# A change to a kernel

A Trainium2 kernel in raw Bass. Each change is traced through the code before it is run; then its result is given, and at the end why.

## The inputs

From the reference program:

~~~python
D_MODEL = 1024
BATCH = 1
SEQ = 256
DEPTH = 2
N_MEM = 256
EPS = 1e-6
A_WIDTH = 512
CONV_WIDTH = 3
POOL_WINDOWS = (2, 4, 8, 16)
POOL_GROUP = 128
B_WIDTH = 512
C_HEADS = 8
C_LATENT = 128
C_HEAD_DIM = 64
IDX_HEADS = 8
IDX_DIM = 64
DSA_TOPK_MAX = 256
Q_BLOCK = 128
REL_BUCKETS = 32
REL_MAX_DIST = 128
D_HEADS = 4
D_KEY = 128
D_VAL = 128
CHUNK = 64
X_HEADS = 4
X_HEAD_DIM = 256
N_KEYS = 128
N_EXPERTS = 16384
PEER_HEADS = 8
PEER_QDIM = 256
PEER_HALF = 128
PEER_TOPK = 16
PEER_BLOCK = 128
EVEN_SPLITS = (512, 512, 512, 512)
ODD_SPLITS = (1024, 128, 512, 64, 8, 512, 512, 512, 512)
EVEN_IN = 2048
ODD_IN = 3784
MIX_WIDTH = 1024
BLOCK = 128
MLA_HEADS = 8
MLA_Q_LORA = 256
MLA_KV_LORA = 128
MLA_NOPE = 64
MLA_ROPE = 32
MLA_V = 64
ROPE_BASE = 10000.0
DIL_HEADS = 8
DIL_HEAD_DIM = 64
DIL_PATTERNS = ((128, 1), (512, 4), (2048, 16))
SWA_Q_HEADS = 16
SWA_KV_HEADS = 2
SWA_HEAD_DIM = 64
SWA_WINDOW = 128
D_FF = -(-8 * D_MODEL // (3 * 256)) * 256
N_ODD = DEPTH // 2
def setup_inputs(seed=0):
    out = dict(first_inputs(seed))
    for name, value in second_inputs(seed + 1).items():
        if name != "x":
            out[name + "_2"] = value
    return out
def setup_inputs(seed=0):
    import zlib
    import numpy as np
    out = dict(_drawn_inputs(seed))
    spreads = {}
    factors = {'even_pool_scale': 2.901,
     'odd_kv_norm': 8.0,
     'odd_hg_norm': 6.684,
     'mem_norm': 5.988,
     'xattn_norm': 7.456,
     'peer_norm': 4.487,
     'e_q_norm_2': 7.498,
     'e_kv_norm_2': 4.002,
     'ffn_norm_2': 2.745,
     'o_sinks_2': 3.558}
    for name, (base, spread) in spreads.items():
        noise = np.random.default_rng([zlib.crc32(name.encode()), seed]).standard_normal(out[name].shape)
        drawn = base * np.exp(spread * noise) if base else spread * noise
        out[name] = __import__('jax').numpy.asarray(drawn.astype(out[name].dtype))
    for name, factor in factors.items():
        out[name] = (out[name] * factor).astype(out[name].dtype)
    return out
~~~

## The kernel

This version passes the check below. Parts that the changes do not touch are left out, as marked.

~~~python
from contextlib import ExitStack
import concourse.bass as bass
from concourse import mybir
import numpy as np
P = 128
T = 256
NT = T // P
D = 1024
DC = D // P
EPS = 1e-6
BLK = 1024
SLOTS = 2
NBUF = 4
BANKS = 4
ALL_BANKS = 8
FAR = -3.0e38
GONE = -3.3e38
HIGH = 3.3e38
NEG = -1.0e30
N_KEYS = 128
# ... lines 21 to 73 left out
def plan_groups():
# ... lines 75 to 94 left out
        for tt in range(NT):
# ... lines 96 to 119 left out
    def peer(l):
# ... lines 121 to 135 left out
        for tt in range(NT):
# ... lines 137 to 177 left out
    for tt in range(NT):
# ... lines 179 to 200 left out
    for half in range(2):
# ... lines 202 to 221 left out
    for tt in range(NT):
# ... lines 223 to 234 left out
    for tt in range(NT):
# ... lines 236 to 253 left out
    for tt in range(NT):
# ... lines 255 to 262 left out
def build_stacks(nc, x, mem, vecs, cst, w_stream, iw_w, sinks, rel_bias, c_cnt, c_neg, c_masks, c_bucket,
                 c_rope, c_dil, c_swa, out):
    groups, blocks = plan_groups()
    NO = {key: n for n, (key, _) in enumerate(groups)}
    BNO = {key: n for n, (key, _) in enumerate(blocks)}
    reader = ["dve" if r == "both" else r for _, r in groups]
    both_no = {key: n for n, key in enumerate(key for key, r in groups if r == "both")}
    assert len(NO) == len(groups) and len(BNO) == len(blocks)
    seen, rank = {"act": 0, "dve": 0}, []
    for r in reader:
        seen[r] += 1
        rank.append(seen[r])
# ... lines 275 to 281 stand in the diff
        holder[turn] = n
        turn = (turn + 1) % ALL_BANKS
    with ExitStack() as ctx:
        def sb(name, shape, dt=F32):
            return ctx.enter_context(nc.sbuf_tensor(name, shape, dt))
        def sem(name):
            return ctx.enter_context(nc.semaphore(name))
        def stage(*wanted):
            with ExitStack() as scope:
                held = [scope.enter_context(nc.sbuf_tensor(name, [P] + list(shape), dt)) for name, shape, dt in wanted]
                return [t[tuple([slice(None)] * (len(w[1]) + 1))] for t, w in zip(held, wanted)]
# ... lines 293 to 299 stand in the diff
            ("att_before", [ATT0], F32), ("att_L", [DEEP, 258], F32), ("att_P", [DEEP, 258], F32),
            ("att_PT", [DEEP, 256], F32), ("att_O", [2, 1024], F32), ("att_gap", [32], F32),
            ("att_OTH", [8, 256], F32R), ("att_OTL", [8, 256], F32R))
        ev_pv, ev_u, ev_c, ev_b, ev_cu, ev_z, ev_s0, ev_s1, ev_s2, ev_s3, ev_pool, ev_cnt, ycat, _, poolH, poolL, \
            ycatH, ycatL, mem_raw = stage(
# ... lines 305 to 311 left out
        _, rel_bucket, rel_rows = stage(("rel_before", [MEM0 - 1024], F32), ("rel_bucket", [512], F32),
                                        ("rel_rows", [512], F32))
        x_k, x_v, x_q = stage(("x_k", [8, 256], F32), ("x_v", [2, 1024], F32), ("x_q", [8, 256], F32))
        pr_qH, pr_qL, _, pr_s, pr_w, pr_v, pr_i, pr_if, pr_c, pr_cw, pr_eq, pr_m, x1_k, x1_v = stage(
# ... lines 316 to 320 left out
        _, pr_hH, pr_hL = stage(("pr_h_before", [8240], F32), ("pr_hH", [DC, T], F32R), ("pr_hL", [DC, T], F32R))
        _, od_hH, od_hL = stage(("od_h_before", [8752], F32), ("od_hH", [DC, T], F32R), ("od_hL", [DC, T], F32R))
        _, od_rels = stage(("od_rels_before", [12848], F32), ("od_rels", [16, T], F32))
# ... lines 324 to 341 left out
        ml_cq, ml_ckv, ml_kr, ml_qB, ml_vB, _, ml_nH, ml_nL, ml_q, ml_k, ml_vA, ml_rope, ml_t, ml_neg, \
            ml_dil, ml_nf = stage(
# ... lines 344 to 349 left out
        _, ml_kB, ml_roots = stage(("ml_before", [MEM0], F32), ("ml_kB", [2, 4, 256], F32), ("ml_roots", [3, 256], F32))
        sw_q, sw_k, sw_v, sw_bias, sw_own = stage(
            ("sw_q", [8, 256], F32), ("sw_k", [2, 256], F32), ("sw_v", [2, 128], F32), ("sw_bias", [32, 256], F32),
            ("sw_own", [2, 128], F32))
        ff_s, ff_f, ff_g, ff_u, _, ff_aH, ff_aL = stage(
            ("ff_s", [2, 256], F32), ("ff_f", [2, 256], F32), ("ff_g", [2, 256], F32), ("ff_u", [2, 256], F32),
            ("ff_gap", [48], F32), ("ff_aH", [FC, 256], F32R), ("ff_aL", [FC, 256], F32R))
# ... lines 357 to 368 stand in the diff
        vec = sb("vec", [P, NVEC])
        con = sb("con", [P, NCST])
        iww = sb("iww", [P, DC, 8])
        rb = sb("rb", [32, 8])
        slotT = sb("slotT", [P, 3, T])
        eps = small[:, 80:81]
        lbv = sb("lbv", [P, 24])
        psum = [ctx.enter_context(nc.psum_tensor(f"bank{i}", [P, 512], F32)) for i in range(ALL_BANKS)]
        psacc = psum[BANKS:]
# ... lines 378 to 383 left out
        FULL = slice(None)
        hn, memn, pr_q, wgt = (hnH, hnL), (memH, memL), (pr_qH, pr_qL), (wgtH, wgtL)
        ident, ones, iota = con[:, 0:128], con[:, 128:256], con[:, 256:384]
# ... lines 387 to 393 left out
        group_done = sem("group_done")
        read_by = {"act": sem("read_by_act"), "dve": sem("read_by_dve")}
        bank_high = sem("bank_high")
        slot_in = [sem(f"slot_in{i}") for i in range(SLOTS)]
        w_high, w_low = sem("w_high"), sem("w_low")
        v_done = sem("v_done")
        values, highs = sem("values"), sem("highs")
        sq_done, hn_done, gathered = sem("sq_done"), sem("hn_done"), sem("squares_gathered")
        chain_v, chain_a = sem("chain_v"), sem("chain_a")
        x_in, mem_in, con_in, cst_in, cnt_in, odd_in_s, rb_in, ml_in, sw_in = [
            sem(n) for n in ("x_in", "mem_in", "tables_in", "small_weights_in", "cnt_in", "odd_consts_in", "relb_in", "mla_consts_in",
                             "swa_bias_in")]
        h_parked, h_back_in, kv_back_in = [sem(n) for n in ("h_parked", "h_back_in", "x1_kv_back_in")]
        kv_parked = [sem(f"x1_kv_parked{i}") for i in range(2)]
        zero_done, ev_y, pooled = sem("zero_done"), sem("ev_y"), sem("pooled")
        att_logits, att_probs = sem("att_logits"), sem("att_probs")
        tops, exps, picks = sem("tops"), sem("exps"), sem("picks")
        onehots, weighted, wgt_high, wgt_low = [sem(n) for n in ("onehots", "weighted", "wgt_high", "wgt_low")]
# ... lines 412 to 418 stand in the diff
        ho_sq_s, silu_s, hg_y, ho_spread = sem("ho_squares"), sem("hg_silu"), sem("hg_y"), sem("ho_roots_spread")
        ckv_sq_s, ckvn_s, rel_used = sem("ckv_sq"), sem("ckvn"), sem("rel_used")
        cq_sq_s, mla_n, mla_qk, ff_low = sem("cq_sq"), sem("mla_normed"), sem("mla_qk"), sem("ff_low")
        zero_rows = sem("zero_rows")
        sinks_turned = sem("sinks_turned")
        eps_set, sink_set = sem("eps_set"), sem("sink_set")
        raw_q = sem("unnormed_queries_low")
        raw_low = sem("unnormed_low")
        gains_squared, gains_made = sem("final_gains_squared"), sem("final_gains_made")
        silu_made, acts_made, own_roots = [sem(n) for n in ("ffn_silu_made", "ffn_acts_made", "roots_by_token")]
        out_done, ffd_done, rows_done = sem("out_done"), sem("ffn_down_block_done"), sem("row_block_done")
# ... lines 430 to 433 left out
        def last_read(b):
            key = freed_by(b)
            if key[0] == "rows":
                return NO[(*key[1:-1], 0)] - 0.5
            if key[0] == "act":
# ... lines 439 to 453 stand in the diff
                    eng.wait_ge(ffd_done, 16 * key[1] + 2 * key[2] + key[3] + 1)
                else:
                    eng.wait_ge(group_done, NO[key] + 1)
            eng.activation(wH[:, b % NBUF, :], raw(b), ACT.Copy).then_inc(w_high, 1)
        pools = [range(BNO[("peer0q", 8, 0)], BNO[("x1k", 4, 0)]),
                 range(BNO[("peer1q", 8, 0)], BNO[("peer1u", 0)] + AHEAD - 9)]
        def split_low(eng, b, i=0):
            if isinstance(i, int) and any(b in (r.start, r.stop) for r in pools):
                eng.wait_ge(w_low, b)
            eng.wait_ge(w_high, i * 4 + (b + 1))
            eng.tensor_tensor(wL[:, b % NBUF, :], raw(b), wH[:, b % NBUF, :].bitcast(F32),
                              ALU.subtract).then_inc(w_low, 1)
# ... lines 466 to 468 left out
        def feed(eng, n, stop=len(blocks)):
            if id(eng) not in fed:
                return
            nxt, split, own = fed[id(eng)]
            while nxt < stop and (nxt < NBUF or last_read(nxt - NBUF) < n):
                if own(nxt):
                    split(eng, nxt)
                nxt += 1
            fed[id(eng)][0] = nxt
        def read_of(eng, key, feeding=True):
# ... lines 479 to 481 left out
            eng.wait_ge(read_by[reader[n]], rank[n])
        def filled(eng, key, feeding=True):
            if feeding:
                feed(eng, NO[key])
            eng.wait_ge(group_done, NO[key] + 1)
# ... lines 487 to 507 left out
        def probs_done(eng, kind, j):
            if kind in ("x0", "x1"):
                read_of(eng, (kind, "S", j))
            else:
                feed(eng, NO[(kind, "S", j)])
                eng.wait_ge(att_probs, probs_base[kind] + j + 1)
        def added(eng, name, c=DC - 1):
# ... lines 515 to 519 left out
        def follows(name):
            order = list(ADDS)
            return order[order.index(name) - 1] if name in order else "ffn1"
# ... lines 523 to 549 left out
        def _(pool):
# ... lines 551 to 555 left out
            pool.memset(small[:, 92:93], EPS * EPS).then_inc(eps_set, 1)
# ... lines 557 to 561 left out
            def park(l):
# ... lines 563 to 577 left out
                b0 = BNO[(f"peer{l}u", 0)]
# ... lines 579 to 584 left out
                pool.dma_start(h_back, h_dram[l]).then_inc(h_back_in, 16)
# ... lines 586 to 588 left out
            pool.wait_ge(group_done, NO[("x0q", 7)] + 1)
# ... lines 590 to 601 left out
            pool.wait_ge(group_done, NO[("iw", NT - 1)] + 1)
# ... lines 603 to 606 left out
            pool.wait_ge(group_done, NO[("dsa", "OT", NT - 1, 1)] + 1)
# ... lines 608 to 629 left out
            for i, (hd, tt) in enumerate(attention_items("swa")):
# ... lines 631 to 633 left out
                pool.tensor_copy(att_L[:, i % DEEP, span:span + 1], snk[:, hd:hd + 1]).then_inc(sink_set, 1)
        @block.tensor
        def _(pe):
            at = [0]
            stands = [0]
            def bank(key):
                n = NO[key]
                assert n == at[0], (key, n, at[0])
                at[0] += 1
                reused(n)
                return psum[bank_of[n]]
# ... lines 645 to 653 left out
            def product(dst, left, right, start, stop):
                (lh, ll), (rh, rl) = left, right
                pe.matmul(dst, lh, rh, start=start, stop=False, skip_group_check=True)
                pe.matmul(dst, ll, rh, start=False, stop=False, skip_group_check=True)
                return pe.matmul(dst, lh, rl, start=False, stop=stop, skip_group_check=True)
            def turned(kind):
                return lambda k: read_of(pe, (kind, "OT", NT - 1, k // 4)) if k % 4 == 0 else None
            def both(pair, *ix):
                return pair[0][ix], pair[1][ix]
            def norm(name, parts, ready, base):
# ... lines 664 to 667 left out
                last.then_inc(group_done, 1)
            def sums_of(name, ps):
# ... lines 670 to 672 left out
                pe.matmul(ps[:, 0:T], ones, sq[:, DC - 1, :], start=False, stop=True).then_inc(group_done, 1)
# ... lines 674 to 685 left out
            def lin(name, ms, src, nk=DC, per=1, width=P, first=None, ready=None, norm_of=None, parts=None, open_groups=LEAD):
# ... lines 687 to 691 left out
                for k in parts if lead else []:
                    if summed is not None and k == 2:
                        sums_of(norm_of, summed)
                    for m, ps in zip(lead, held):
                        blk = w((name, m, 0))
# ... lines 697 to 701 left out
                        if k == parts[-1]:
                            last.then_inc(group_done, 1)
# ... lines 704 to 706 left out
                for m in ms[len(lead):]:
                    ps = bank((name, m))
                    rows = raw_rows(norm_of) if m in raws else src
                    for k in range(nk):
                        blk = w((name, m, k // 8))
# ... lines 712 to 717 left out
                    last.then_inc(group_done, 1)
            def token_major(keys, wkeys, src, cols=512, first=0):
                held, per = [bank(key) for key in keys], DC // len(wkeys)
                for k in range(DC):
                    rhs = both(w(wkeys[k // per]), FULL, slice(k % per * cols, (k % per + 1) * cols))
                    for tt, ps in enumerate(held, first):
                        last = product(ps[:, 0:cols], both(src, FULL, k, slice(tt * P, (tt + 1) * P)), rhs,
                                       k == 0, k == DC - 1)
                        if k == DC - 1:
                            last.then_inc(group_done, 1)
# ... lines 728 to 735 left out
            def attention(kind, q_of, k_of, v_of):
# ... lines 737 to 739 left out
                def turn_outputs(half, j):
                    read_of(pe, (kind, "O", j))
                    for tt in range(NT):
# ... lines 743 to 746 left out
                        last.then_inc(group_done, 1)
                for i in range(len(items) + ATT_LAG_O):
                    if i < len(items):
# ... lines 750 to 756 left out
                        last.then_inc(group_done, 1)
# ... lines 758 to 760 left out
                    if 0 <= j < len(items):
# ... lines 762 to 766 left out
                        last.then_inc(group_done, 1)
                    j = i - ATT_LAG_O
                    if 0 <= j < len(items):
# ... lines 770 to 776 left out
                        last.then_inc(group_done, 1)
# ... lines 778 to 801 left out
            def peer(l):
                p = f"peer{l}"
                for b in range(2):
# ... lines 805 to 812 left out
                    for tt in range(NT):
                        for f in range(2):
# ... lines 815 to 820 left out
                            last.then_inc(group_done, 1)
                if l == 0:
                    keys_values(1)
                n0, b0 = NO[(p + "slotT", 0)], BNO[(p + "u", 0)]
# ... lines 825 to 828 left out
                def acts(i, c):
                    if isinstance(i, int) and 4 * i + c < BANKS:
                        evacuated(c)
                    else:
                        pe.wait_ge(u_read, i * 4 + (l * N_KEYS + c + 1 - BANKS))
                    pe.wait_ge(w_low, i * 4 + (b0 + c + 1))
                    blk = both((wH, wL), FULL, (b0 + c) % NBUF)
                    for k in range(DC):
                        last = product(psum[c % BANKS][:, 0:T], both(blk, FULL, slice(k * P, (k + 1) * P)),
                                       both(hn, FULL, k), k == 0, k == DC - 1)
                    last.then_inc(u_done, 1)
                def tokens(i, j):
                    if not isinstance(i, int):
                        pe.wait_ge(g_read, i * 4 + (l * T // 4 + j + 1 - BANKS))
                    elif j >= NT:
                        evacuated(BANKS + j)
                    pe.wait_ge(onehots, i * 4 + (l * T // 4 + j + 1))
                    for m in range(4):
                        k = (4 * j + m) % 8
                        last = pe.matmul(psacc[j][:, m * P:(m + 1) * P], onehot[:, k, :], onehot[:, 8 + k, :],
                                         start=True, stop=True)
                    last.then_inc(g_done, 1)
                def outs(i, c):
# ... lines 852 to 864 stand in the diff
                    for j in range(4):
                        acts(i, j)
                for j in range(2):
                    acts(0, AHEAD - 4 + j)
                for tt in range(NT):
                    ps = bank((p + "slotT", tt))
                    pe.wait_ge(picks, NT * l + tt + 1)
                    for k, src in enumerate((pr_g[tt], pr_i1[tt], pr_i2[tt])):
                        last = pe.transpose(ps[:, k * P:(k + 1) * P], src.rearrange("p a b -> p (a b)"), ident)
                    last.then_inc(group_done, 1)
# ... lines 875 to 879 left out
                with pe.Fori(1, T // 16) as i:
                    for j in range(4):
                        acts(i, AHEAD + j)
                        tokens(i, j)
                with pe.Fori(0, (N_KEYS - AHEAD - T // 4) // 4) as i:
                    for j in range(4):
                        acts(i, AHEAD + T // 4 + j)
# ... lines 887 to 904 stand in the diff
                summed = bank(("norm", f))
                held = [bank((f + "gu", m, s)) for m, s in pairs[0:LEAD]]
                for k in range(DC):
                    if k == 2:
                        sums_of(f, summed)
                    for (m, s), ps in zip(pairs, held):
                        blk = w((f + "gu", m, s))
                        if (m, s) == (0, 0):
                            normed(f, k)
                        last = product(ps[:, 0:T], both(blk, FULL, slice(k * P, (k + 1) * P)), both(hn, FULL, k),
                                       k == 0, k == DC - 1)
                        if k == DC - 1:
                            last.then_inc(group_done, 1)
                for m, s in pairs[LEAD:]:
                    ps = bank((f + "gu", m, s))
                    blk = w((f + "gu", m, s))
                    for k in range(DC):
                        last = product(ps[:, 0:T], both(blk, FULL, slice(k * P, (k + 1) * P)), both(hn, FULL, k),
                                       k == 0, k == DC - 1)
                    last.then_inc(group_done, 1)
# ... lines 925 to 930 left out
            pe.matmul(ps[0:8, :], rb[:, :], rel_bucket[0:32], start=True, stop=True).then_inc(group_done, 1)
# ... lines 932 to 934 left out
            for j in range(4):
                ps = bank(("pool", j))
                pe.wait_ge(pooled, j + 1)
                product(ps[:, 0:T], both(w(("pool",)), FULL, slice(j * P, (j + 1) * P)),
                        both((poolH, poolL), FULL, j), True, True).then_inc(group_done, 1)
# ... lines 940 to 944 left out
            def level(*lvs):
                for lv in lvs:
# ... lines 947 to 950 left out
                    for half in range(2):
# ... lines 952 to 956 left out
                        last.then_inc(group_done, 1)
            def scores(tt):
                for hd in range(8):
# ... lines 960 to 962 left out
                    pe.matmul(ps[:, 0:span], od_iq[r, hd // 2, tt * P:(tt + 1) * P], od_ik[r, 0:span],
                              start=True, stop=True).then_inc(group_done, 1)
# ... lines 965 to 973 left out
            last.then_inc(group_done, 1)
# ... lines 975 to 978 left out
            for tt in range(NT):
# ... lines 980 to 984 left out
                last.then_inc(group_done, 1)
# ... lines 986 to 1004 left out
            last.then_inc(group_done, 1)
# ... lines 1006 to 1009 left out
            for hd in range(4):
# ... lines 1011 to 1014 left out
                pe.matmul(ps[:, P:T], od_hi[:, 1, c], hg_S[:, hd * 2 + 1, :], start=False,
                          stop=True).then_inc(group_done, 1)
# ... lines 1017 to 1023 left out
            last.then_inc(group_done, 1)
            lin("odd_in", [4, 5], hn)
            pe.wait_ge(ho_spread, 1)
            for half in range(2):
                pe.matmul(bank(("ho_root", half))[:, :], ones, hg_f[:, half * 512:(half + 1) * 512],
                          start=True, stop=True).then_inc(group_done, 1)
# ... lines 1030 to 1033 left out
            for j in range(4):
# ... lines 1035 to 1041 left out
                last.then_inc(group_done, 1)
# ... lines 1043 to 1059 left out
            for b in range(4):
                for e in range(2):
                    for s in range(2):
                        ps = bank(("uq", 2 * b + e, s))
                        blk = w(("uq", b))
# ... lines 1065 to 1068 left out
                        last.then_inc(group_done, 1)
            for hd in range(8):
                ps = bank(("uk", hd))
                product(ps[0:96, 0:T], both(w(("uk",)), FULL, slice(hd * 96, (hd + 1) * 96)),
                        both((ml_nH, ml_nL), FULL, 2), True, True).then_inc(group_done, 1)
            for tt in range(NT):
                ps = bank(("va", tt))
                product(ps[:, :], both((ml_nH, ml_nL), FULL, 2, slice(tt * P, (tt + 1) * P)),
                        both(w(("va",)), FULL, slice(0, 512)), True, True).then_inc(group_done, 1)
# ... lines 1078 to 1099 left out
        def _(act):
# ... lines 1101 to 1110 left out
            def root(key, n, dst=root_sb, cols=T, bias=eps):
                if key[0] == "norm" and key[1] not in ("mem", "x0"):
                    assert rank[NO[key]] == reads[0] + 1, key
                    reads[0] += 1
                    act.wait_ge(group_done, NO[key] + 1)
# ... lines 1116 to 1120 left out
            def high(dst, src, key=None):
# ... lines 1122 to 1126 left out
                act.activation(dst, src, ACT.Copy).then_inc(highs, 1)
            def high_of(key, dst, scale=1.0, src=lambda ps: ps[:, 0:T]):
                ps = filled(act, key)
                act.activation(dst, src(ps), ACT.Copy, scale=scale).then_inc(bank_high, 1)
            def squares(name, then=None):
                i = NORM_NO[name]
                if name != "final":
                    act.activation(small[:, 81:82], eps, ACT.Sqrt)
                ahead = None if name == "final" else ADDS[follows(name)]
                if name == "mix2":
                    act.wait_ge(gains_made, 1)
                for c in range(DC):
                    if ahead and c < DC - 1:
                        feed(act, NO[(ahead, c)] + 1)
                    if name != "final":
# ... lines 1142 to 1147 stand in the diff
                        act.activation(raw_rows(name)[0][:, c, :], h[:, c, :], ACT.Copy,
                                       scale=raw_gain(name, c)).then_inc(highs, 1)
                if name in RAW:
                    feed(act, NO[RAW[name][0]])
                if name in ("mix1", "mix2"):
# ... lines 1153 to 1155 left out
                if name != "final":
                    root(("norm", name), D, bias=small[:, 92:93] if name == "mix2" else eps)
                if name in REWRITTEN:
                    for c in range(DC):
                        splits[0] += 1
                        act.wait_ge(values, splits[0])
                        act.activation(hnH[:, c, :], sq[:, c, :], ACT.Copy).then_inc(highs, 1)
                        if name == "mix1" and c == 1:
                            read_of(act, ("odd_in", CKV), False)
                            act.activation(od_ckvn, od_ckv, ACT.Square).then_inc(ckv_sq_s, 1)
                        if name == "mix1" and c in (2, 5):
                            feed(act, NO[RAW[name][c // 2]] + 1)
                        if name != "mix1" and c == 6:
                            feed(act, NO[RAW[name][0]] + 1)
                    if name != "mix1":
# ... lines 1171 to 1176 left out
            def copy(key, dst, rows=P, cols=T, scale=1.0):
                ps = take(key)
                act.activation(dst, ps[0:rows, 0:cols], ACT.Copy, scale=scale).then_inc(read_by["act"], 1)
            def attention(kind):
# ... lines 1181 to 1187 left out
                for i in range(len(items) + ATT_LAG_O):
                    if i < len(items):
# ... lines 1190 to 1199 left out
                        if i >= DEEP:
                            act.wait_ge(group_done, NO[(kind, "PT", i - DEEP)] + 1)
# ... lines 1202 to 1214 left out
                    if 0 <= j < len(items):
# ... lines 1216 to 1218 left out
                        if j >= DEEP:
                            act.wait_ge(group_done, NO[(kind, "O", j - DEEP)] + 1)
                        act.activation(att_PT[:, j % DEEP, 0:span], ps[:, 0:span], ACT.Copy).then_inc(read_by["act"], 1)
# ... lines 1222 to 1241 left out
            def peer(l):
# ... lines 1243 to 1266 left out
                feed(act, NO[(p + "slotT", 0)])
                b0 = BNO[(p + "u", 0)]
                assert fed[id(act)][0] == b0 + NBUF
                def acted(i, c):
                    act.wait_ge(u_done, i * 4 + (l * N_KEYS + c + 1))
                    if l or not isinstance(i, int) or 4 * i + c >= 2:
                        act.wait_ge(act_parked[c % 2], i * 32 + 16 * (l * N_KEYS // 2 + c // 2))
                    act.activation(act_out[:, c % 2, :], psum[c % BANKS][:, 0:T],
                                   ACT.Gelu_apprx_tanh).then_inc(u_read, 1)
                    split_high(act, b0 + NBUF + c, i)
# ... lines 1277 to 1279 left out
                def gated(i, j):
                    act.wait_ge(g_done, i * 4 + (l * T // 4 + j + 1))
                    act.activation(gates[:, :, bass.ds(i * 16 + 4 * j, 4)],
                                   psacc[j][:, :].rearrange("p (t n) -> p n t", t=4), ACT.Copy).then_inc(g_read, 1)
                def acts_back(i, c):
                    act.wait_ge(act_parked[c % 2], i * 32 + 16 * (l * N_KEYS // 2 + c // 2 + 1))
                    act.dma_start(act_in[:, c % 4, :].unsqueeze(1), act_dram[bass.ds(i * 4 + c, 1)].rearrange(
                        "a p t -> p a t")).then_inc(act_back[c % 4], 16)
# ... lines 1288 to 1294 stand in the diff
                    acted(0, j)
                with act.Fori(1, AHEAD // 4 - 2) as i:
                    for j in range(4):
                        acted(i, j)
                for j in range(2):
# ... lines 1300 to 1305 left out
                for tt in range(NT):
                    ps = take((p + "slotT", tt))
                    act.activation(slotT[:, :, tt * P:(tt + 1) * P], ps[:, 0:3 * P].rearrange("p (a b) -> p a b", a=3),
                                   ACT.Copy).then_inc(read_by["act"], 1)
# ... lines 1310 to 1314 left out
                with act.Fori(0, T // 16) as i:
# ... lines 1316 to 1320 left out
                with act.Fori(0, (N_KEYS - AHEAD - T // 4) // 4 - 1) as i:
# ... lines 1322 to 1328 left out
                for c in range(1, 3):
                    weights_high(0, c + 1)
                    acts_back(0, c + 5)
                    split_high(act, b0 + N_KEYS + 3 + c)
                with act.Fori(0, N_KEYS // 4 - 2) as i:
                    for j in range(4):
                        weights_high(i, 4 + j)
                        acts_back(i, 8 + j)
                        split_high(act, b0 + N_KEYS + 6 + j, i)
                for c in range(N_KEYS - 5, N_KEYS - 1):
                    weights_high(0, c + 1)
                    if c + 3 < N_KEYS:
                        split_high(act, b0 + N_KEYS + 3 + c)
                for b in range(b0 + 2 * N_KEYS, b0 + 2 * N_KEYS + 3):
# ... lines 1343 to 1352 stand in the diff
                for m in range(FC):
                    read_of(act, (f + "gu", m, 0))
                    act.activation(ff_s[:, m % 2, :], ff_g[:, m % 2, :], ACT.Silu).then_inc(silu_made, 1)
                    if m:
                        feed(act, NO[(f + "gu", m - 1, 1)])
                        act.wait_ge(acts_made, l * FC + m)
                        act.activation(ff_aH[:, m - 1, :], ff_f[:, (m - 1) % 2, :], ACT.Copy).then_inc(highs, 1)
                feed(act, NO[(f + "gu", FC - 1, 1)])
                act.wait_ge(acts_made, (l + 1) * FC)
                act.activation(ff_aH[:, FC - 1, :], ff_f[:, (FC - 1) % 2, :], ACT.Copy).then_inc(highs, 1)
            def raw_high(c):
                act.activation(hnH[:, c, :], h[:, c, :], ACT.Copy, scale=raw_gain("mix0", c)).then_inc(highs, 1)
            act.wait_ge(eps_set, 2)
            act.activation(small[:, 81:82], eps, ACT.Sqrt)
# ... lines 1367 to 1383 left out
            act.activation(small[:, 56:64], small[:, 56:64], ACT.Sqrt, bias=eps).then_inc(gains_made, 1)
            act.wait_ge(zero_done, 2)
            ps = take(("relb",))
            act.activation(rel_rows[0:8], ps[0:8, :], ACT.Copy).then_inc(read_by["act"], 1)
# ... lines 1388 to 1511 left out
        def _(dve):
# ... lines 1513 to 1544 left out
            def rms(name):
# ... lines 1546 to 1548 left out
                H, L = (memH, memL) if name == "mem" else hn
# ... lines 1550 to 1579 left out
            def gather(name, c):
                if name in GATHERED and 0 < c < DC - 1:
# ... lines 1582 to 1584 left out
                    dve.tensor_tensor(sq[:, 0, :], sq[:, 0, :], sq[:, c, :], ALU.add).then_inc(gathered, 1)
            def add(name, nxt):
                for m in range(DC):
                    ps = take((ADDS[name], m))
                    dve.tensor_tensor(h[:, m, :], h[:, m, :], ps[:, 0:T], ALU.add).then_inc(read_by["dve"], 1)
# ... lines 1590 to 1592 left out
            def attention(kind):
# ... lines 1594 to 1601 left out
                for i in range(len(items) + ATT_LAG_O):
                    if i < len(items):
# ... lines 1604 to 1613 left out
                        else:
                            ps = take((kind, "S", i))
                            L = att_L[:, i % DEEP, :]
                            bias = att_bias(kind, hd, tt)[:, 0:span]
                            logits, turned, least = ps[:, 0:span], -scale, HIGH
                            if kind == "dsa":
                                dve.scalar_tensor_tensor(L[:, 0:span], ps[:, 0:span], scale, bias, ALU.mult,
                                                         ALU.add).then_inc(read_by["dve"], 1)
                                dve.wait_ge(read_by["dve"], reads[0])
                                logits, bias, turned = L[:, 0:span], od_sel[:, tt, 0:span], -1.0
# ... lines 1624 to 1642 left out
            def peer(l):
# ... lines 1644 to 1646 left out
                b0 = BNO[(p + "u", 0)]
# ... lines 1648 to 1751 left out
                for j in range(4):
                    rows(0, j)
                    if j == 0:
                        split_low(dve, b0 + POOLED - 1)
                    split_low(dve, b0 + POOLED + j)
                with dve.Fori(1, T // 16) as i:
                    for j in range(4):
                        rows(i, j)
                        split_low(dve, b0 + POOLED + j, i)
                with dve.Fori(0, (N_KEYS - AHEAD - T // 4) // 4 - 1) as i:
                    for j in range(4):
                        split_low(dve, b0 + POOLED + T // 4 + j, i)
# ... lines 1764 to 1767 left out
                for b in range(b0 + N_KEYS - 1, b0 + N_KEYS + 3):
                    split_low(dve, b)
                with dve.Fori(0, N_KEYS // 4 - 1) as i:
                    for j in range(4):
                        weigh(i, 2 + j)
                        weights_low(i, 1 + j)
                        split_low(dve, b0 + N_KEYS + 3 + j, i)
                for c in range(N_KEYS - 4, N_KEYS - 1):
                    if c + 2 < N_KEYS:
                        weigh(0, c + 2)
# ... lines 1778 to 1793 stand in the diff
            def cross(l):
                x = f"x{l}"
                rms(x)
                if l == 0:
                    dve.wait_ge(table_out, 16)
# ... lines 1799 to 1802 left out
                add(x, f"peer{l}")
# ... lines 1804 to 1839 left out
            dve.tensor_tensor(small[:, 56:64], gains[0], gains[0], ALU.mult).then_inc(gains_squared, 1)
            dve.wait_ge(cst_in, 48)
            dve.tensor_scalar(snk[:, :], snk[:, :], -1.0, None, ALU.mult).then_inc(sinks_turned, 1)
# ... lines 1843 to 1921 left out
            dve.tensor_scalar(hg_k, hg_f.rearrange("p (a b) -> p a b", a=4), -1.0, 1.0, ALU.mult,
                              ALU.add).then_inc(hg_prod, 1)
# ... lines 1924 to 1968 left out
            def weighed(tt):
                sc = od_sc[:, tt, 0:(tt + 1) * P]
                for hd in range(8):
# ... lines 1972 to 1974 left out
                    else:
                        dve.scalar_tensor_tensor(sc, relevance(tt, hd), od_iw[:, tt, hd:hd + 1], sc, ALU.mult,
                                                 ALU.add).then_inc(rel_used, 1)
# ... lines 1978 to 2034 left out
            def outputs_by_root():
                read_of(dve, ("ho_sq",))
                link(dve.reciprocal(small[:, 48:56], small[:, 48:56]))
                dve.tensor_tensor(hg_f.rearrange("p (a b) -> p a b", a=8), spread(ident, 1, 8),
                                  spread(small[:, 48:56], 2, P), ALU.mult).then_inc(ho_spread, 1)
# ... lines 2040 to 2060 left out
            def own(scratch):
                for tt in range(NT):
                    dve.tensor_tensor_reduce(scratch[:, tt, 0:P], root_sb[:, tt * P:(tt + 1) * P], ident, 1.0, 0.0, ALU.mult,
                                             ALU.max, small[:, 48 + tt:49 + tt]).then_inc(own_roots, 1)
# ... lines 2065 to 2106 left out
            for hd in range(8):
# ... lines 2108 to 2111 left out
                dve.tensor_tensor(ml_q[r, hd, :], ml_t[r, 0, :], ml_t[r, 1, :], ALU.add).then_inc(mla_qk, 1)
# ... lines 2113 to 2184 left out
    for n, (key, _) in enumerate(blocks):
# ... lines 2186 to 2192 left out
        elif name in ("x0k", "x1k"):
            b = chunk(a["xattn_wkv"][int(name[1])], m)
        elif name in ("x0v", "x1v"):
            wv = a["xattn_wkv"][int(name[1])][:, D + m * 512:D + (m + 1) * 512]
            b = cut(wv[key[2] * 256:(key[2] + 1) * 256], slice(None))
        elif name in ("x0q", "x1q"):
            b = chunk(a["xattn_wq"][int(name[1])], m)
        elif name in ("x0o", "x1o"):
            b = chunk(a["xattn_wo"][int(name[1])], m)
        elif name in ("peer0q", "peer1q"):
            b = chunk(a["peer_wq"][int(name[4])], m)
        elif name in ("peer0key", "peer1key"):
            keys = a["peer_keys"][int(name[4])].reshape(16, P, P)[8 * m:8 * m + 8]
            b = keys.transpose(2, 0, 1).reshape(P, -1)
        elif name in ("peer0u", "peer1u"):
            u = a["peer_u"][int(name[4])][m * P:(m + 1) * P]
            b = u.reshape(P, DC, P).transpose(2, 1, 0).reshape(P, -1)
        elif name in ("peer0v", "peer1v"):
# ... lines 2211 to 2241 left out
        elif name in ("ffn0gu", "ffn1gu"):
            b = chunk(a["f_w_gate_up_2"][int(name[3])], key[2] * FC + m)
        elif name in ("ffn0d", "ffn1d"):
# ... lines 2245 to 2287 left out
~~~

## The check

Each version is built for the chip and then run in the instruction-level simulator with its race detector on. The run must end, and the outputs must be finite and agree with the reference within bounds. A version can fail by a data race, a semaphore race, a deadlock, NaN or inf, wrong values, a read of memory that it has not written, or a refusal by the build. The simulator fills memory that was never written with NaN and refuses most reads of bytes that still belong to an earlier tile. The race detector takes semaphore waits and drains, with what follows from them, as order. Queue order serves between TensorE's matmuls and transposes, except in the row-tile case below; on another engine it does not order a compute instruction's write after an earlier compute instruction's read, whatever the distance. It also counts as data races, when nothing orders them, two engines on one PSUM bank and 32-partition quadrant, reads included; two matmuls from different row tiles of one tiling mode into one bank and quadrant; and two Pool instructions in which different Q7 cores both read or both write the same 16 partitions, the cores being counted from each operand's start partition. A wait on an engine's compute instruction covers its earlier compute instructions. Most reads of SBUF or PSUM bytes last written under another tensor's name are refused, padding included.

## Change 1, to the kernel above

~~~diff
--- before.py
+++ after.py
@@ -275,7 +275,7 @@
     bank_of, before, holder, turn = [], [], {}, 0
     for n, (key, _) in enumerate(groups):
         turned = ("peer0turned", "peer1turned")
-        turn = BANKS + key[1] if key[0] in ("peer0slotT", "peer1slotT") else key[1] if key[0] in turned else \
+        turn = BANKS + key[1] if key[0] in ("peer0slotT", "peer1slotT") else BANKS + key[1] // 2 if key[0] in turned else \
             0 if groups[n - 1][0][0] in turned else turn
         bank_of.append(turn)
         before.append(holder.get(turn))
@@ -293,7 +293,7 @@
         AR = 32768 - DC * T
         h = stage(("h_before", [AR], F32), ("h", [DC, T], F32))[1]
         (gates,) = stage(("gates", [N_KEYS, T], F32))
-        h_back, sums = stage(("h_back", [DC, T], F32), ("sums", [NT, D], F32))
+        (h_back,) = stage(("h_back", [DC, T], F32))
         MEM0, ATT0 = AR - 2 * DC * T - 16, AR - 2 * DC * T - 9344
         _, memH, memL = stage(("mem_before", [MEM0], F32), ("memH", [DC, T], F32R), ("memL", [DC, T], F32R))
         _, att_L, att_P, att_PT, att_O, _, att_OTH, att_OTL = stage(
@@ -357,12 +357,12 @@
         sb("arena", [P, 32768])
         ring = sb("ring", [P, SLOTS, 2 * BLK])
         wH, wL = sb("wH", [P, NBUF, BLK], F32R), sb("wL", [P, NBUF, BLK], F32R)
+        small = sb("small", [P, 96])
+        snk = sb("snk", [P, 16])
         (sq,) = stage(("sq", [DC, T], F32))
         (onehot,) = stage(("onehot", [16, P], F32))
         act_in, wgtH, wgtL = stage(("act_in", [4, T], F32), ("wgtH", [2, T], F32R), ("wgtL", [2, T], F32R))
         sb("shared", [P, DC * T])
-        small = sb("small", [P, 96])
-        snk = sb("snk", [P, 16])
         hnH, hnL = sb("hnH", [P, DC, T], F32R), sb("hnL", [P, DC, T], F32R)
         act_out = sb("act_out", [P, 2, T])
         root_sb, mem_root = act_out[:, 0, :], act_out[:, 1, :]
@@ -412,7 +412,6 @@
         u_done, u_read, g_done, g_read = [sem(n) for n in ("u_done", "u_read", "g_done", "g_read")]
         act_parked = [sem(f"act_parked{i}") for i in range(2)]
         act_back = [sem(f"act_back{i}") for i in range(4)]
-        act_sums, dve_sums = sem("act_sums"), sem("dve_sums")
         bucket_in, table_out, rows_out = [sem(n) for n in ("bucket_in", "rel_table_out", "relb_rows_out")]
         lb_max, lb_exp = sem("lb_max"), sem("lb_exp")
         hg_sig, hg_ln, hg_diff, hg_exp, hg_prod = [sem(n) for n in ("hg_sig", "hg_ln", "hg_diff", "hg_exp", "hg_prod")]
@@ -439,15 +438,19 @@
                 return len(groups)
             if key[0] == "ffd":
                 return NO[(f"ffn{key[1]}d", key[2])] - 0.5
-            return NO[(f"peer{key[1]}slotT", NT - 1)] if key[0] == "peer" else NO[key]
+            if key[0] == "peer":
+                return NO[(f"peer{key[1]}turned", DC - 1)] if key[2] == N_KEYS - 1 else NO[(f"peer{key[1]}slotT", NT - 1)]
+            return NO[key]
         def split_high(eng, b, i=0):
             eng.wait_ge(slot_in[b // 2 % SLOTS], i * 16 + 16 * (b // 4 + 1))
             if b >= NBUF:
                 key = freed_by(b - NBUF)
                 if key[0] == "act":
                     eng.wait_ge(u_done, i * 4 + (key[1] * N_KEYS + key[2] + 1))
+                elif key[0] == "peer" and key[2] == N_KEYS - 1:
+                    eng.wait_ge(group_done, NO[(f"peer{key[1]}turned", DC - 1)] + 1)
                 elif key[0] == "peer":
-                    eng.wait_ge(v_done, i * 4 + (key[1] * N_KEYS + key[2] + 1))
+                    eng.wait_ge(v_done, i * 4 + (key[1] * (N_KEYS - 1) + key[2] + 1))
                 elif key[0] == "rows":
                     eng.wait_ge(rows_done, 3 * ROWS.index(key[1:-1]) + key[-1] + 1)
                 elif key[0] == "ffd":
@@ -852,13 +855,17 @@
                     pe.wait_ge(wgt_low, i * 4 + (l * N_KEYS + c + 1))
                     pe.wait_ge(w_low, i * 4 + (b0 + N_KEYS + c + 1))
                     blk = both((wH, wL), FULL, (b0 + N_KEYS + c) % NBUF)
-                    for tt in range(NT):
-                        for half in range(2):
-                            last = product(psacc[2 * tt + half][:, :],
-                                           both(wgt, FULL, c % 2, slice(tt * P, (tt + 1) * P)),
-                                           both(blk, FULL, slice(half * 512, (half + 1) * 512)),
-                                           isinstance(i, int) and (i, c) == (0, 0), False)
-                    last.then_inc(v_done, 1)
+                    for m in range(DC):
+                        last = product(psacc[m // 2][:, m % 2 * T:(m % 2 + 1) * T],
+                                       both(blk, FULL, slice(m * P, (m + 1) * P)), both(wgt, FULL, c % 2),
+                                       isinstance(i, int) and c == 0 and m % 2 == 0, False)
+                        if c == N_KEYS - 1:
+                            assert at[0] == NO[(p + "turned", m)]
+                            at[0] += 1
+                            if m % 2:
+                                last.then_inc(group_done, 2)
+                    if c < N_KEYS - 1:
+                        last.then_inc(v_done, 1)
                 for j in range(4):
                     acts(0, j)
                 with pe.Fori(1, AHEAD // 4 - 1) as i:
@@ -887,18 +894,12 @@
                 pe.wait_ge(g_read, (l + 1) * T // 4)
                 for j in range(4):
                     outs(0, j)
-                with pe.Fori(1, N_KEYS // 4) as i:
+                with pe.Fori(1, N_KEYS // 4 - 1) as i:
                     for j in range(4):
                         outs(i, j)
+                for c in range(N_KEYS - 4, N_KEYS):
+                    outs(0, c)
                 stands[0] = b0 + 2 * N_KEYS
-                for half in range(2):
-                    for by in (act_sums, dve_sums):
-                        pe.wait_ge(by, 2 * l + half + 1)
-                    for c in range(4 * half, 4 * half + 4):
-                        ps = bank((p + "turned", c))
-                        for tt in range(NT):
-                            last = pe.transpose(ps[:, tt * P:(tt + 1) * P], sums[:, tt, c * P:(c + 1) * P], ident)
-                        last.then_inc(group_done, 1)
             def ffn(l):
                 f = f"ffn{l}"
                 pairs = [(m, s) for m in range(FC) for s in range(2)]
@@ -1142,6 +1143,8 @@
                         added(act, follows(name), c)
                     if i and c == 0:
                         act.wait_ge(hn_done, DC * i)
+                    if name in ("mix1", "mix2") and c == 5:
+                        act.wait_ge(group_done, NO[(follows(name) + "turned", DC - 1)] + 1)
                     act.activation(sq[:, c, :], h[:, c, :], ACT.Square,
                                    scale=small[:, 56 + c:57 + c] if name == "mix2" else 1.0).then_inc(sq_done, 1)
                     if name in RAW:
@@ -1288,7 +1291,7 @@
                 def weights_high(i, c):
                     act.wait_ge(weighted, i * 4 + (l * N_KEYS + c + 1))
                     if not isinstance(i, int) or 4 * i + c >= 2:
-                        act.wait_ge(v_done, i * 4 + (l * N_KEYS + c - 1))
+                        act.wait_ge(v_done, i * 4 + (l * (N_KEYS - 1) + c - 1))
                     act.activation(wgtH[:, c % 2, :].unsqueeze(1), gates[:, bass.ds(i * 4 + c, 1), :],
                                    ACT.Copy).then_inc(wgt_high, 1)
                 for j in range(4):
@@ -1343,10 +1346,6 @@
                     split_high(act, b)
                 fed[id(act)][0] = b0 + 2 * N_KEYS + 3
                 act.activation(small[:, 83:84], eps, ACT.Sqrt)
-                act.wait_ge(v_done, (l + 1) * N_KEYS)
-                for half in range(2):
-                    act.activation(sums[:, 0, half * 512:(half + 1) * 512], psacc[half][:, :],
-                                   ACT.Copy).then_inc(act_sums, 1)
             def ffn(l):
                 f = f"ffn{l}"
                 squares(f)
@@ -1778,16 +1777,16 @@
                     weights_low(0, c + 1)
                     if c + 3 < N_KEYS:
                         split_low(dve, b0 + N_KEYS + 3 + c)
-                for b in range(b0 + 2 * N_KEYS, b0 + 2 * N_KEYS + 3):
+                for b in range(b0 + 2 * N_KEYS, b0 + 2 * N_KEYS + 2):
                     split_low(dve, b)
                 fed[id(dve)][0] = b0 + 2 * N_KEYS + 3
-                dve.wait_ge(v_done, (l + 1) * N_KEYS)
-                for half in range(2):
-                    dve.tensor_copy(sums[:, 1, half * 512:(half + 1) * 512], psacc[2 + half][:, :]).then_inc(dve_sums, 1)
                 dve.wait_ge(h_back_in, 16 * (l + 1))
                 for c in range(DC):
                     ps = take((p + "turned", c), False)
-                    dve.tensor_tensor(h[:, c, :], h_back[:, c, :], ps[:, 0:T], ALU.add).then_inc(read_by["dve"], 1)
+                    dve.tensor_tensor(h[:, c, :], h_back[:, c, :], ps[:, c % 2 * T:(c % 2 + 1) * T],
+                                      ALU.add).then_inc(read_by["dve"], 1)
+                    if c == 0:
+                        split_low(dve, b0 + 2 * N_KEYS + 2)
                     gather("mix2" if l else "mix1", c - 1)
                     raw_lower("mix2" if l else "mix1", c - 1)
                 raw_lower("mix2" if l else "mix1", DC - 1)
~~~

### Trace

1. The diff, hunk by hunk.
- `turned` groups move from bank `key[1]` to bank `4 + key[1]//2`.
- The arena stage `sums` goes and `h_back` stays.
- `small` and `snk` are allocated before the stages that alias `shared`.
- The semaphores `act_sums` and `dve_sums` go.
- `last_read` and `split_high` treat v block 127 through `group_done`, and the layer base of `v_done` becomes `l * (N_KEYS - 1)`.
- `outs` multiplies with the block as left operand and `wgt` as right, into `psacc[m // 2]` halves, and the last trip posts `group_done` by 2.
- The `outs` loop is split 4 + 120 + 4, and the PE transposes go.
- `squares` gets a wait at c = 5 for mix1 and mix2.
- `weights_high` gets the new `v_done` base.
- ACT and DVE evacuations go.
- DVE reads `ps[:, c % 2 * T:...]` and moves one `split_low` behind the first add.

2. Shape of the new product. The left operand is `blk[:, m*128:(m+1)*128]`, 128 rows of experts by 128 model columns. The right operand is `wgt[:, c%2, 0:256]`, experts by tokens. The output is [128, 256] for model chunk m, which is what the transposes gave before. Bank `psacc[m//2]` holds m even in columns 0:256 and m odd in 256:512, 2 KiB in all. DVE's slice `c % 2 * T` and `bank_of = 4 + c//2` name the same place.

3. Does the shared bank lose a partial sum? Start is true only for an int i with c == 0 and m even. At c = 0, m = 0 the first matmul clears the bank on all four quadrants and writes 0:256. The next two products accumulate there. At m = 1 start is false, bits 256:512 are clear, so the first matmul overwrites and the others add. The Trainium skill's PSUM page gives this idiom, `first_mm` only on the first matmul of the bank with disjoint columns. In the Fori, i is not an int, and the tail has c = 124..127, so no second clear occurs. It closes.

4. Loop coverage. `outs(0, 0..3)`, then i = 1..30 gives 4..123, then 124..127. That is 128 trips. `v_done` gets 127 per layer. In the Fori j is 0..3, so neither branch on 127 is taken at the wrong time.

5. `v_done` waits. `weights_high` for c = 2, l = 0 waits for 1, the completion of outs 0, which read slot 0. For c = 127 it waits for 126, outs 125. With l = 1, c = 2 it waits for 128, outs 0 of layer 1. `split_high` of b0+258 frees c = 126 and waits for l*127 + 127, reachable. The looped splits reach b0+6+128+3+116 = b0+253, freeing c = 121; then b0+254 and 255 free 122 and 123. None needs c = 127, and b0+259 does so through `group_done`.

6. Group counting. Between slotT and turned, PE takes no bank, so `assert at[0] == NO[(p + "turned", m)]` holds for m = 0. m = 1, 3, 5, 7 each add 2, total 8 for eight groups, so later waits keep their values. Turned 0 needs NO+1 and the count jumps to NO+2: met. All these increments come from PE in order. The overview says compute semaphores go by 1, while the Bass rule says they can. Does an increment of 2 on a matmul fail? The Bass rule says must only for DMA, by 16; nothing printed refuses 2. A small doubt stays.

7. Bank conflict at the end. DVE reads bank 4 once m = 1 of trip 127 is complete, while PE writes banks 5 to 7. PE starts and completes matmuls in program order, so bank 4 is quiet. For turned 2, the count must reach NO[turned 0]+3, met after m = 3. No overlap. The next groups start at bank 0; its last users were the `acts` products read by Gelu. PE has since waited for `wgt_low`, which follows `wgt_high` on ACT, later than those reads. Later use of bank 4 waits for turned 1, the latest holder, whose DVE read covers turned 0. Tokens in banks 4..7 are covered by `pe.wait_ge(g_read, ...)`.

8. Aliases in `shared`, 2048 fp32: act_in is 0:1024, wgtH 1024:1536, wgtL 1536:2048. As `sq`, c = 0..3 cover act_in, 4 is wgtH[0], 5 is wgtH[1], 6 and 7 are wgtL. Trip 127 reads slot 1. Does ACT's square overwrite an operand in use?
- c = 0..3: DVE's reads of act_in precede `weighted`, which ACT awaited.
- c = 4: wgtH[0] is last read in trip 126; ACT waited for `v_done` l*127 + 127 in the split of b0+258.
- c = 5: wgtH[1] is read until m = 7 of trip 127. The added `act.wait_ge(group_done, NO[...DC - 1] + 1)` stands before the write.
- c = 6, 7 follow.

DVE's `gather` writes `sq[:, 0, :]` only, in act_in. This closes.

9. `small` moves 448 bytes ahead of `shared`; the stages and `shared` move together, so their overlap is the same. The total is unchanged.

10. h and gates. h is gates rows 120..127, written after turned c, thus after all weights are read. `h_back` is rows 0..7; its DMA wait is in left-out lines, as is any other use of `v_done` there. Nothing printed contradicts them.

11. The moved split. DVE does b0+256 and 257, then turned 0, then b0+258. Trip 127 needs only b0+255, so PE reaches m = 1 without it. `split_low` waits `w_high`, which ACT posts after trip 126. `take(..., False)` does not feed, so the early setting of `fed` causes no out-of-order `w_low`.

12. Feeding of b0+259. `last_read` is now NO[turned 7]. In `squares`, ACT splits it after the loop, at the `RAW` feed. Can a cycle form? ACT in the loop waits for DVE adds and for turned 7. DVE waits for turned groups and ACT's `highs` of c-1. PE's trip 127 waits for neither. By the time of the feed, turned 7 is reached. No cycle.

13. Removed waits: ACT's and DVE's `v_done` full counts. ACT gets c = 127 through the c = 5 wait; DVE through taking turned 0 to 7. Layer 1's first write of wgtH[0] and [1] follows both. `follows("mix1")` must give "peer0" for the key; `ahead` already uses the same helper.

14. Forecast: the riskiest new access is ACT's write of `sq[:, 5, :]` over wgtH[1] during trip 127, closed by the added `group_done` wait. Remaining doubt lies in left-out waits and the increment by 2. The version should pass.

Verdict before the run: it passes the check (chance of passing: 80 in 100).

### Result

The version passed the check. It also gave the right result on a Trainium2 chip.

## Why change 1 passed

A near version failed with a data race:

~~~text
PsumBankConflict: PSUM bank conflict (core 0): DVE READ(bank4) and the earlier PE WRITE(bank4) both use PSUM bank 4, partitions 0-31, and nothing orders them: the earlier instruction is PE instruction #8511 and engine DVE is only synchronized with PE instructions through #8508.
Prior Instruction I-3861 :  PE Matmult out=[dt.float32@bank4_set+256:[[512, 128], [1, 256]]] in=[dt.float32r@wgtL_set+256:[[512, 128], [1, 256]], dt.float32r@wH_set+2176:[[4096, 128], [1, 128]]] start_tensor_calc=False stop_tensor_calc=False tile_size=(128, 128) tile_position=(0, 0)  update:S[group_done]++1
[cut]
~~~

From that version to this one:

~~~diff
--- before.py
+++ after.py
@@ -863,5 +863,6 @@
                             assert at[0] == NO[(p + "turned", m)]
                             at[0] += 1
-                            last.then_inc(group_done, 1)
+                            if m % 2:
+                                last.then_inc(group_done, 2)
                     if c < N_KEYS - 1:
                         last.then_inc(v_done, 1)
~~~

The easiest place to break is the shared bank at the end of `outs`. Hunk 1 puts `turned` chunks 0 and 1 in bank 4, chunk 0 in columns 0:256 and chunk 1 in 256:512. On trip 127 DVE's `take((p + "turned", c), False)` for c = 0 may read bank 4 once `group_done` reaches `NO[...] + 1`. PE must by then have finished chunk 1 as well. `if m % 2: last.then_inc(group_done, 2)` does this: nothing is posted after m = 0, and m = 1 posts both.

The near version posted 1 after every m. Its message shows it: the write is `bank4_set+256`, the m = 1 half, with `group_done++1`. DVE was synchronized through #8508, and the write is #8511, the third matmul of the m = 1 product. So #8508 is the last of m = 0. Different columns do not help: the check and the Trainium skill's PSUM page both count a conflict per bank and 32-partition quadrant.

Accumulation in the shared bank holds because only c = 0 with even m starts, so the odd half finds its bits clear and overwrites. The other new overlap, ACT's `sq` chunk 5 over `wgtH` slot 1, is kept by the `group_done` wait added at c == 5.

The trace in hindsight. Step 7 decided it: it found that bank 4 is quiet only once m = 1 is complete, which is what the near run shows. The recounts agree: 128 trips, 127 `v_done` per layer, 8 groups from four increments of 2, splits to b0+253 in the loop, 448 bytes, and the `sq` slices over `wgtH`. The run and the chip settle the doubt of step 6: an increment of 2 on a matmul is accepted. Steps 8 (`weigh`), 10 (the DMA into `h_back`), 11 (`take`) and 13 (`follows` in part) rested on left-out lines; the pass found no fault there.

To carry over. When a change packs two result groups into one PSUM bank and 32-partition quadrant, and the second's matmuls do not wait for the reader of the first, check that no count releasing that reader is posted before the last matmul of the second has completed, even when the columns are disjoint.
